# Transformer layer with two attention branches, paged cache and gated feed-forward

A Trainium2 kernel in Tile, and a series of changes to it. Each change is traced through the code, then its result is given.

The kernel runs 256 prompt tokens and 64 decode tokens through one layer: a norm, projections, a softmax branch and a stick-breaking branch, gates, an output projection, a feed-forward block and a final norm. Dense products split each float32 operand into a high and a low part and accumulate three matmuls per pair in PSUM, except for the decode rows of `v`, which stack both parts and take two. Attention is written as Python generators (`gen_prompt`, `gen_scores`, `gen_soft`, `gen_values`), which `merge` interleaves with projection generators so that TensorE has work while cache pages arrive by indirect DMA. Tiles of one tag share that tag's slots, and a new tile takes a slot only after every access to the slot's earlier tile. The waits between engines that the data needs come from the tracked reads and writes of each tile.

## The inputs

The reference program's inputs, by name, type and shape:

~~~text
x_prompt: float32 [1, 256, 1024]
x_sample: float32 [8, 8, 1024]
cache_moba_k: float32 [1, 80, 128, 8, 64]
cache_moba_v: float32 [1, 80, 128, 8, 64]
cache_sb_k: float32 [1, 80, 128, 8, 64]
cache_sb_v: float32 [1, 80, 128, 8, 64]
page_table: int32 [8, 8]
g_mix: float32 [1, 1024]
w_in: float32 [1, 1024, 5120]
w_branch_moba: float32 [1, 512, 1024]
w_branch_sb: float32 [1, 512, 1024]
w_out: float32 [1, 1024, 1024]
g_ffn: float32 [1, 1024]
w_ffn_gate: float32 [1, 1024, 2816]
w_ffn_up: float32 [1, 1024, 2816]
w_ffn_down: float32 [1, 2816, 1024]
g_final: float32 [1024]
~~~

## The kernel

This version passes the check below.

~~~python
import numpy as np
import concourse.bass as bass
import concourse.tile as tile
from concourse import mybir
F32 = mybir.dt.float32
F32R = mybir.dt.float32r
I32 = mybir.dt.int32
AF = mybir.ActivationFunctionType
ALU = mybir.AluOpType
AX = mybir.AxisListType
PSUM = bass.MemoryType.PSUM
P = 128
D = 1024
KD = 8
NP_ = 256
NS = 64
T = NP_ + NS
DEC_B, DEC_S = 8, 8
H, HD = 8, 64
HP = H // 2
FF = 2816
KF = FF // P
N_PAGES, PAGE = 8, 128
PAST = N_PAGES * PAGE
OWN = DEC_S
NCOL = OWN + PAST
EPS = 1e-6
NEG = -1e30
SCALE = 0.125
SB, TB, OB, DB = 1, 2, 2, 2
RB = 6
def r32(ap):
    return ap.bitcast(F32)
class Net:
    def __init__(self, nc, tc, I, O):
        self.nc, self.tc, self.I, self.O = nc, tc, I, O
        self.n = 0
    def uid(self, s):
        self.n += 1
        return f"{s}_{self.n}"
    def split(self, hi, lo, raw):
        self.nc.scalar.activation(hi, raw, AF.Copy)
        self.nc.vector.tensor_tensor(lo, raw, r32(hi), ALU.subtract)
    def weights(self, src, shape):
        nc = self.nc
        raw = self.wpool.tile([P, 1024], F32, name=self.uid("wr"), tag="wr", bufs=3)
        n = int(np.prod(shape))
        nc.sync.dma_start(raw[:, :n], src)
        hi = self.wpool.tile([P, 1024], F32R, name=self.uid("wh"), tag="wh", bufs=2)
        lo = self.wpool.tile([P, 1024], F32R, name=self.uid("wl"), tag="wl", bufs=2)
        self.split(hi[:, :n], lo[:, :n], raw[:, :n])
        if len(shape) == 2:
            return [t[:, :n].rearrange("p (a b) -> p a b", a=shape[0]) for t in (hi, lo)]
        return [t[:, :n].rearrange("p (a b c) -> p a b c", a=shape[0], b=shape[1]) for t in (hi, lo)]
    def acc(self, ps, pairs, first=True, last=True):
        nc = self.nc
        todo = []
        for (wh, wl), (xh, xl) in pairs:
            todo += [(wh, xh), (wh, xl), (wl, xh)]
        for i, (w, x) in enumerate(todo):
            nc.tensor.matmul(ps, w, x, start=first and i == 0, stop=last and i == len(todo) - 1)
    def dense_ps(self, cols=T):
        return self.pp.tile([P, cols], F32, name=self.uid("dps"), tag="d", bufs=DB)
    def constants(self):
        nc, I, c = self.nc, self.I, self.cpool
        self.idx_k = c.tile([P, DEC_B * N_PAGES], I32, name="idx_k")
        self.idx_v = c.tile([P, 2, DEC_B], I32, name="idx_v")
        pidx = c.tile([P, 2], I32, name="pidx")
        pt_k = c.tile([P, DEC_B * N_PAGES], I32, name="pt_k")
        pt_v = c.tile([P, DEC_B], I32, name="pt_v")
        pt = I["pt"]
        nc.sync.dma_start(pidx, I["c_pidx"])
        nc.sync.dma_start(pt_k, bass.AP(tensor=pt.tensor, offset=pt.offset, ap=[[0, P], [1, DEC_B * N_PAGES]]))
        nc.sync.dma_start(pt_v, bass.AP(tensor=I["ptT"].tensor, offset=I["ptT"].offset,
                                        ap=[[DEC_B, N_PAGES], [0, 16], [1, DEC_B]]))
        nc.vector.tensor_scalar(self.idx_k, pt_k, PAGE, None, op0=ALU.mult)
        nc.vector.tensor_tensor(self.idx_k, self.idx_k, pidx[:, 0:1].to_broadcast([P, DEC_B * N_PAGES]), ALU.add)
        for h in range(2):
            nc.vector.tensor_scalar(self.idx_v[:, h], pt_v, 32, h, op0=ALU.mult, op1=ALU.add)
            nc.vector.tensor_tensor(self.idx_v[:, h], self.idx_v[:, h], pidx[:, 1:2].to_broadcast([P, DEC_B]), ALU.add)
    def constants2(self):
        nc, I, c = self.nc, self.I, self.cpool
        self.ident = c.tile([P, P], F32, name="ident")
        self.ones = c.tile([P, P], F32, name="ones")
        self.cosr = c.tile([P, T], F32, name="cosr")
        self.sinr = c.tile([P, T], F32, name="sinr")
        self.rstd = c.tile([P, T], F32, name="rstd")
        self.rtok = c.tile([P, 4], F32, name="rtok")
        self.diag = c.tile([P, 2, P], F32, name="diag")
        self.small = c.tile([P, 24 + 2 * OWN + 4 + 1], F32, name="small")
        nc.sync.dma_start(self.small, I["c_small"])
        self.g_mix, self.g_ffn, self.g_fin = (self.small[:, 8 * i:8 * i + 8] for i in range(3))
        self.own_mask = [self.small[:, 24 + OWN * i:24 + OWN * (i + 1)] for i in range(2)]
        self.order = self.small[:, 24 + 2 * OWN:24 + 2 * OWN + 4]
        self.eps = self.small[:, 24 + 2 * OWN + 4:24 + 2 * OWN + 5]
        nc.vector.memset(self.ones, 1.0)
    def constants3(self):
        nc, I = self.nc, self.I
        nc.sync.dma_start(self.cosr, I["c_cos"])
        nc.sync.dma_start(self.sinr, I["c_sin"])
        nc.sync.dma_start(self.ident, I["c_ident"])
        nc.sync.dma_start(self.diag, I["c_diag"])
    def rms(self, sq, out):
        ps = self.dense_ps()
        for k in range(KD):
            self.nc.tensor.matmul(ps, self.ones, sq[:, k], start=k == 0, stop=k == KD - 1)
        self.rsqrt(ps, out)
    def rsqrt(self, ps, out):
        nc = self.nc
        v = self.stg.tile([P, T], F32, name=self.uid("ms"), tag="y", bufs=3)
        w = self.stg.tile([P, T], F32, name=self.uid("nw"), tag="y", bufs=3)
        nc.scalar.activation(out, ps, AF.Sqrt, bias=self.eps, scale=1.0 / D)
        nc.vector.tensor_scalar(v, ps, 1.0 / D, EPS, op0=ALU.mult, op1=ALU.add)
        nc.vector.reciprocal(out, out)
        nc.vector.tensor_mul(w, out, out)
        nc.vector.tensor_mul(w, w, v)
        nc.vector.tensor_scalar(w, w, -0.5, 1.5, op0=ALU.mult, op1=ALU.add)
        nc.vector.tensor_mul(out, out, w)
    def load_x(self):
        nc = self.nc
        xp = self.xpool
        self.xh = xp.tile([P, KD, T], F32R, name="xh")
        self.xl = xp.tile([P, KD, T], F32R, name="xl")
        self.xs = xp.tile([P, KD, P], F32R, name="xs")
        x = self.tmp0.tile([P, KD, T], F32, name="x0")
        sq = self.tmp0.tile([P, KD, T], F32, name="sq0")
        for g in range(4):
            s = slice(2 * g, 2 * g + 2)
            nc.sync.dma_start(x[:, s], self.I["x"][:, s])
        for k in range(KD):
            g = self.g_mix[:, k:k + 1]
            nc.scalar.activation(self.xh[:, k], x[:, k], AF.Copy, scale=g)
            nc.vector.scalar_tensor_tensor(self.xl[:, k], x[:, k], g, r32(self.xh[:, k]), op0=ALU.mult, op1=ALU.subtract)
        for k in range(KD):
            nc.gpsimd.tensor_tensor(sq[:, k], x[:, k], x[:, k], ALU.mult)
        nc.scalar.activation(self.xs[:, :, 0:NS], r32(self.xh[:, :, NP_:T]), AF.Copy)
        nc.vector.tensor_copy(self.xs[:, :, NS:P], r32(self.xl[:, :, NP_:T]))
        return sq
    def rstd_1(self, sq):
        nc = self.nc
        self.rms(sq, self.rstd)
        nc.vector.tensor_mul(self.cosr, self.cosr, self.rstd)
        nc.vector.tensor_mul(self.sinr, self.sinr, self.rstd)
    def rstd_tok(self):
        nc = self.nc
        ps = self.pp.tile([P, 512], F32, name=self.uid("tp"), tag="t", bufs=TB)
        for i in range(2):
            nc.tensor.transpose(ps[:, i * P:(i + 1) * P], self.rstd[:, i * P:(i + 1) * P], self.ident)
        nc.tensor.transpose(ps[:NS, 2 * P:3 * P], self.rstd[:, NP_:T], self.ident)
        nc.vector.tensor_copy(self.rtok[:, 0:2], ps[:, 0:2 * P:P])
        nc.vector.tensor_copy(self.rtok[0:NS, 2:3], ps[:NS, 2 * P:2 * P + 1])
        nc.scalar.activation(self.rtok[NS:P, 2:3], ps[:NS, 2 * P:2 * P + 1], AF.Copy)
    def project(self, f):
        w = self.weights(self.I["w_in"][f], (KD, P))
        ps = self.dense_ps()
        self.acc(ps, [((w[0][:, k], w[1][:, k]), (self.xh[:, k], self.xl[:, k])) for k in range(KD)])
        return ps
    def branch_tiles(self, br):
        t = {n: self.fpool.tile([P, HP, T], F32, name=f"{n}T{br}", tag="F5", bufs=6) for n in ("q", "k")}
        t["v"] = self.vpool.tile([P, 2, H * HD], F32, name=f"v{br}")
        t["vs"] = self.vpool.tile([P, H * HD], F32, name=f"vs{br}")
        t["o"] = self.opool.tile([P, HP, T], F32, name=f"oT{br}")
        self.nc.gpsimd.memset(t["vs"][NS:], 0.0)
        return t
    def qk_tile(self, br, which, hp, ps):
        nc = self.nc
        y = self.B[br]["qk"[which]][:, hp]
        if br == 0:
            rot = self.stg.tile([P, T], F32, name=self.uid("rot"), tag="rot", bufs=2)
            for q in range(4):
                s = q ^ 1
                nc.scalar.activation(rot[32 * q:32 * q + 32], ps[32 * s:32 * s + 32], AF.Copy)
            nc.vector.tensor_mul(y, ps, self.cosr)
            nc.vector.tensor_mul(rot, rot, self.sinr)
            nc.vector.tensor_add(y, y, rot)
        else:
            nc.vector.tensor_mul(y, ps, self.rstd)
        if which:
            nc.sync.dma_start(self.O[f"k{br}"][hp], y)
    def v_half(self, br, c):
        nc, t = self.nc, self.B[br]
        ws = [self.weights(self.I[f"w_v{br}"][c, kh], (4, 256)) for kh in range(2)]
        w = [(ws[k // 4][0][:, k % 4], ws[k // 4][1][:, k % 4]) for k in range(KD)]
        st = self.stg
        cs = slice(256 * c, 256 * c + 256)
        for i in range(2):
            ps = self.dense_ps(256)
            a = slice(i * P, i * P + P)
            self.acc(ps, [((self.xh[:, k, a], self.xl[:, k, a]), w[k]) for k in range(KD)])
            nc.scalar.activation(t["v"][:, i, cs], ps, AF.Copy, scale=self.rtok[:, i:i + 1])
        ps = self.dense_ps(256)
        for k in range(KD):
            for j in range(2):
                nc.tensor.matmul(ps, self.xs[:, k], w[k][j], start=k + j == 0, stop=k + j == KD)
        tmp = st.tile([NS, 256], F32, name=self.uid("vt"), tag="vt", bufs=1)
        nc.scalar.activation(tmp, ps[NS:P], AF.Copy, scale=self.rtok[NS:P, 2:3])
        nc.vector.scalar_tensor_tensor(t["vs"][:NS, cs], ps[:NS], self.rtok[:NS, 2:3], tmp, op0=ALU.mult, op1=ALU.add)
        if c:
            for i in range(2):
                nc.sync.dma_start(self.O[f"v{br}"][i * P:(i + 1) * P], t["v"][:, i])
            nc.sync.dma_start(self.O[f"v{br}"][NP_:], t["vs"][:NS])
    def gen_proj(self, br):
        self.B[br] = self.branch_tiles(br)
        for which, hp in [(w, h) for w in range(2) for h in range(HP)]:
            ps = self.project(16 * br // 2 + 4 * which + hp)
            yield 3.3
            self.qk_tile(br, which, hp, ps)
        for c in range(2):
            self.v_half(br, c)
            yield 6.9
    def gen_gate(self, br):
        for e in range(KD):
            n = 8 * br + e
            if n % HP == 0:
                self.gates.append(self.fpool.tile([P, HP, T], F32, name=f"gate{n // HP}", tag="F5", bufs=6))
            ps = self.project(16 + n)
            yield 3.3
            y = self.stg.tile([P, T], F32, name=self.uid("y"), tag="y", bufs=3)
            self.nc.vector.tensor_mul(y, ps, self.rstd)
            self.nc.scalar.activation(self.gates[n // HP][:, n % HP], y, AF.Sigmoid)
    def gen_prompt(self, br):
        nc, t, w = self.nc, self.B[br], self.work
        q, k = t["q"], t["k"]
        for u in range(2):
            a, sums = [], []
            for half in range(2):
                n = NP_ - half * P
                S = self.pp.tile([P, 2, 512], F32, name=self.uid("S"), tag="s", bufs=SB)
                for i in range(2):
                    for e in range(2):
                        r = slice(HD * e, HD * e + HD)
                        nc.tensor.matmul(S[:, e, i * n:(i + 1) * n], q[r, 2 * u + i, half * P:half * P + P],
                                         k[r, 2 * u + i, half * P:NP_], start=True, stop=True)
                z = w.tile([P, 2, 2, n], F32, name=self.uid("z"), tag=f"z{half}", bufs=1)
                Sv = S[:, :, :2 * n].rearrange("p e (i k) -> p e i k", i=2)
                dg = self.diag[:, br, None, :].to_broadcast([P, 2, P])
                for e in range(2):
                    nc.vector.tensor_tensor(z[:, e, :, 0:P], Sv[:, e, :, 0:P], dg, ALU.add)
                    if half == 0:
                        nc.scalar.activation(z[:, e, :, P:], Sv[:, e, :, P:], AF.Copy)
                zh = z.rearrange("p e i k -> p (e i) k")
                zf = z.rearrange("p e i k -> p (e i k)")
                yield 2.0
                if br == 0:
                    sm = w.tile([P, 16], F32, name=self.uid("sm"), tag="sm", bufs=2)
                    mx, sums, rs = sm[:, 0:4], sm[:, 4:8], sm[:, 8:12]
                    nc.vector.tensor_reduce(mx, zh, AX.X, ALU.max)
                    nc.vector.tensor_scalar(mx, mx, -SCALE, None, op0=ALU.mult)
                    for h in range(4):
                        nc.scalar.activation(zh[:, h], zh[:, h], AF.Exp, bias=mx[:, h:h + 1], scale=SCALE,
                                             accum_out=sums[:, h:h + 1])
                    nc.vector.reciprocal(rs, sums)
                    for h in range(4):
                        nc.vector.tensor_scalar(zh[:, h], zh[:, h], rs[:, h:h + 1], None, op0=ALU.mult)
                    a.append(zh)
                else:
                    s = w.tile([P, 4, n], F32, name=self.uid("s"), tag=f"s{half}", bufs=1)
                    kp = w.tile([P, 4, n], F32, name=self.uid("kp"), tag="s2", bufs=1)
                    nc.scalar.activation(kp.rearrange("p h k -> p (h k)"), zf, AF.Sigmoid, scale=-SCALE)
                    nc.scalar.activation(s.rearrange("p h k -> p (h k)"), zf, AF.Sigmoid, scale=SCALE)
                    nc.vector.memset(zh[:, :, 0:1], 1.0)
                    for h in range(4):
                        nc.vector.tensor_tensor_scan(zh[:, h, 1:], kp[:, h, :n - 1], self.zeros.to_broadcast([P, n - 1]),
                                                     initial=1.0, op0=ALU.mult, op1=ALU.add)
                    nc.vector.tensor_mul(s, s, zh)
                    a.append(s)
            yield 0.5
            pt0 = w.tile([P, 4, P], F32, name=self.uid("pt"), tag="pta", bufs=1)
            pt1 = w.tile([P, 4, 2, P], F32, name=self.uid("pt"), tag="ptb", bufs=1)
            for g in range(3):
                tp = self.pp.tile([P, 512], F32, name=self.uid("tp"), tag="t", bufs=TB)
                for i in range(4):
                    if g == 2:
                        src = a[0][:, i, 0:P]
                    else:
                        h, half = 2 * g + i // 2, i % 2
                        src = a[half][:, h, (1 - half) * P:(2 - half) * P]
                    nc.tensor.transpose(tp[:, i * P:(i + 1) * P], src, self.ident)
                if g == 2:
                    nc.vector.tensor_copy(pt0.rearrange("p h k -> p (h k)"), tp)
                else:
                    nc.scalar.activation(pt1[:, 2 * g:2 * g + 2].rearrange("p h a k -> p (h a k)"), tp, AF.Copy)
            yield 1.5
            po = self.pp.tile([P, 2, NP_], F32, name=self.uid("po"), tag="o", bufs=OB)
            for i in range(2):
                for kt in (1, 0):
                    for e in range(2):
                        h = 2 * e + i
                        r = slice(HD * e, HD * e + HD)
                        c0 = (2 * (2 * u + i) + e) * HD
                        mv = pt1[:, h].rearrange("p a k -> p (a k)") if kt else pt0[:, h]
                        nc.tensor.matmul(po[r, i, :NP_ if kt else P], t["v"][:, kt, c0:c0 + HD], mv,
                                         start=kt == 1, stop=kt == 0)
            nc.scalar.activation(t["o"][:, 2 * u:2 * u + 2, :NP_], po, AF.Copy)
            yield 1.5
    def load_k(self, br, b, half):
        raw = self.craw.tile([P, 4, 512], F32, name=self.uid("kr"), tag="cr", bufs=RB)
        for g in range(4):
            n = b * N_PAGES + half * 4 + g
            self.nc.gpsimd.indirect_dma_start(
                out=raw[:, g], out_offset=None, in_=self.I[f"ck{br}"],
                in_offset=bass.IndirectOffsetOnAxis(ap=self.idx_k[:, n:n + 1], axis=0))
        return raw
    def load_v(self, br, b, half):
        raw = self.craw.tile([P, 4, 512], F32, name=self.uid("vr"), tag="cr", bufs=RB)
        self.nc.gpsimd.indirect_dma_start(
            out=raw.rearrange("p a b -> p (a b)"), out_offset=None, in_=self.I[f"cv{br}"],
            in_offset=bass.IndirectOffsetOnAxis(ap=self.idx_v[:, half, b:b + 1], axis=0))
        return raw
    def gen_scores(self, br, u, box):
        nc, t = self.nc, self.B[br]
        QS = self.QS[u % 2]
        qbase = QS.rearrange("p a b -> p (a b)")
        for e in range(2):
            r = slice(HD * e, HD * e + HD)
            src = t["q"][r, :, NP_ + 16 * u:NP_ + 16 * u + 16].rearrange("p h (x q) -> p h x q", x=2)
            c = qbase[r, 8 * e:8 * e + 8]
            dst = bass.AP(tensor=c.tensor, offset=c.offset, ap=[list(c.ap[0]), [P + 16, HP], [64, 2], [1, 8]])
            if e:
                nc.scalar.activation(dst, src, AF.Copy)
            else:
                nc.vector.tensor_copy(dst, src)
        own = self.pp.tile([P, 512], F32, name=self.uid("own"), tag="t", bufs=TB)
        for hp in range(HP):
            nc.tensor.matmul(own[:, :16], QS[:, hp], t["k"][:, hp, NP_ + 16 * u:NP_ + 16 * u + 16],
                             start=hp == 0, stop=hp == HP - 1)
        zo = self.work.tile([P, OWN], F32, name=self.uid("zo"), tag="zo", bufs=2)
        for x in range(2):
            r = slice(64 * x, 64 * x + 64)
            nc.vector.tensor_tensor(zo[r], own[r, 8 * x:8 * x + 8], self.own_mask[br][r], ALU.add)
        S = self.pp.tile([P, 2, 512], F32, name=self.uid("S"), tag="s", bufs=SB)
        for half in range(2):
            raw = [self.load_k(br, 2 * u + x, half) for x in range(2)]
            for hp in range(HP):
                for x in range(2):
                    nc.tensor.matmul(S[64 * x:64 * x + 64, half], QS[:, hp, 64 * x:64 * x + 64],
                                     raw[x][:, :, hp * P:(hp + 1) * P], start=hp == 0, stop=hp == HP - 1)
                yield 0.9
        box["S"], box["zo"] = S, zo
    def gen_soft(self, br, u, box):
        nc, w = self.nc, self.work
        S, zo = box["S"].rearrange("p a b -> p (a b)"), box["zo"]
        p = w.tile([P, 8, N_PAGES, 16], F32, name=self.uid("p"), tag="p", bufs=1)
        pown = w.tile([P, P], F32, name=self.uid("pown"), tag="pown", bufs=2)
        nc.gpsimd.memset(pown, 0.0)
        owns = [(slice(64 * x, 64 * x + 64), slice(16 * u + 8 * x, 16 * u + 8 * x + 8)) for x in range(2)]
        if br == 0:
            st = w.tile([P, 32], F32, name=self.uid("st"), tag="st", bufs=2)
            g, v1, v2, nb, m = st[:, 0:4], st[:, 4:5], st[:, 5:9], st[:, 9:14], st[:, 14:19]
            sums, rs = st[:, 19:24], st[:, 24:25]
            Sb = S.rearrange("p (b k) -> p b k", b=4)
            nc.vector.tensor_reduce(g, Sb, AX.X, ALU.add)
            nc.vector.tensor_reduce(m[:, 1:5], Sb, AX.X, ALU.max)
            nc.vector.tensor_reduce(m[:, 0:1], zo, AX.X, ALU.max)
            nc.vector.memset(nb[:, 0:1], 0.0)
            nc.vector.tensor_reduce(v1, g, AX.X, ALU.min)
            nc.vector.scalar_tensor_tensor(v2, g, v1, self.order, op0=ALU.is_equal, op1=ALU.mult)
            nc.vector.tensor_reduce(v1, v2, AX.X, ALU.max)
            nc.vector.tensor_scalar(nb[:, 1:5], v2, v1, NEG, op0=ALU.is_equal, op1=ALU.mult)
            nc.vector.tensor_tensor(m, m, nb, ALU.add)
            nc.vector.tensor_reduce(v1, m, AX.X, ALU.max)
            nc.vector.tensor_scalar(nb, nb, v1, SCALE, op0=ALU.subtract, op1=ALU.mult)
            for i in range(4):
                nc.scalar.activation(
                    p[:, :, 2 * i:2 * i + 2].rearrange("p j g q -> p g j q"),
                    Sb[:, i].rearrange("p (g j q) -> p g j q", g=2, j=8),
                    AF.Exp, bias=nb[:, 1 + i:2 + i], scale=SCALE, accum_out=sums[:, 1 + i:2 + i])
            for r, cs in owns:
                nc.scalar.activation(pown[r, cs], zo[r], AF.Exp, bias=nb[r, 0:1], scale=SCALE, accum_out=sums[r, 0:1])
            nc.vector.tensor_reduce(rs, sums, AX.X, ALU.add)
            nc.vector.reciprocal(rs, rs)
            box["rs"] = rs
        else:
            s = w.tile([P, NCOL], F32, name=self.uid("s"), tag="s0", bufs=1)
            kp = w.tile([P, NCOL], F32, name=self.uid("kp"), tag="s2", bufs=1)
            z = w.tile([P, NCOL], F32, name=self.uid("z"), tag="z0", bufs=1)
            nc.scalar.activation(kp[:, :OWN], zo, AF.Sigmoid, scale=-SCALE)
            nc.scalar.activation(kp[:, OWN:], S, AF.Sigmoid, scale=-SCALE)
            nc.scalar.activation(s[:, :OWN], zo, AF.Sigmoid, scale=SCALE)
            nc.scalar.activation(s[:, OWN:], S, AF.Sigmoid, scale=SCALE)
            nc.vector.memset(z[:, 0:1], 1.0)
            nc.vector.tensor_tensor_scan(z[:, 1:], kp[:, :NCOL - 1], self.zeros.to_broadcast([P, NCOL - 1]), initial=1.0,
                                         op0=ALU.mult, op1=ALU.add)
            for j in range(2):
                a, d = (v[:, OWN:].rearrange("p (g j q) -> p j g q", g=N_PAGES, j=8)[:, 4 * j:4 * j + 4] for v in (s, z))
                nc.vector.tensor_mul(p[:, 4 * j:4 * j + 4], a, d)
            for r, cs in owns:
                nc.vector.tensor_mul(pown[r, cs], s[r, :OWN], z[r, :OWN])
        yield 0.0
        PT = []
        pf = p.rearrange("p j g q -> p j (g q)")
        for g in range(2):
            tp = self.pp.tile([P, 512], F32, name=self.uid("tp"), tag="t", bufs=TB)
            for i in range(4):
                nc.tensor.transpose(tp[:, i * P:(i + 1) * P], pf[:, 4 * g + i], self.ident)
            pt = w.tile([P, 4, P], F32, name=self.uid("pt"), tag=f"pt{g}", bufs=1)
            if g:
                nc.vector.tensor_copy(pt.rearrange("p j r -> p (j r)"), tp)
            else:
                nc.scalar.activation(pt.rearrange("p j r -> p (j r)"), tp, AF.Copy)
            PT += [pt[:, j] for j in range(4)]
        tp = self.pp.tile([P, 512], F32, name=self.uid("tp"), tag="t", bufs=TB)
        nc.tensor.transpose(tp[:, :P], pown, self.ident)
        pto = w.tile([P, P], F32, name=self.uid("pto"), tag="pto", bufs=1)
        nc.vector.tensor_copy(pto, tp[:, :P])
        box["PT"] = [pto] + PT
        yield 1.0
    def gen_values(self, br, u, box):
        nc, t, w = self.nc, self.B[br], self.work
        PT = box["PT"]
        po = self.pp.tile([P, 512], F32, name=self.uid("po"), tag="o", bufs=OB)
        vs = [[t["vs"]], [t["vs"]]]
        for j in range(9):
            if j % 4 == 1:
                for x in range(2):
                    raw = self.load_v(br, 2 * u + x, j // 4)
                    vs[x] += [raw[:, i] for i in range(4)]
            for x in range(2):
                nc.tensor.matmul(po[64 * x:64 * x + 64], PT[j][:, 64 * x:64 * x + 64], vs[x][j], start=j == 0, stop=j == 8)
            yield 0.9
        o = w.tile([P, 512], F32, name=self.uid("o"), tag="o", bufs=1)
        if br == 0:
            nc.scalar.activation(o, po, AF.Copy, scale=box["rs"])
        else:
            nc.scalar.activation(o, po, AF.Copy)
        tp = self.pp.tile([P, 512], F32, name=self.uid("tp"), tag="t", bufs=TB)
        for hp in range(HP):
            nc.tensor.transpose(tp[:, hp * P:(hp + 1) * P], o[:, hp * P:(hp + 1) * P], self.ident)
        for e in range(2):
            r = slice(HD * e, HD * e + HD)
            a = tp[r, 8 * e:8 * e + 8]
            src = bass.AP(tensor=a.tensor, offset=a.offset, ap=[list(a.ap[0]), [P + 16, HP], [64, 2], [1, 8]])
            dst = t["o"][r, :, NP_ + 16 * u:NP_ + 16 * u + 16].rearrange("p h (x q) -> p h x q", x=2)
            if e:
                nc.scalar.activation(dst, src, AF.Copy)
            else:
                nc.vector.tensor_copy(dst, src)
        yield 0.5
    def merge_branches(self):
        nc, I = self.nc, self.I
        m, y = self.mpool, self.stg
        oh = [m.tile([P, HP, T], F32R, name=f"oh{b}") for b in range(2)]
        ol = [m.tile([P, HP, T], F32R, name=f"ol{b}") for b in range(2)]
        for b in range(2):
            for hp in range(HP):
                self.split(oh[b][:, hp], ol[b][:, hp], self.B[b]["o"][:, hp])
        mh = m.tile([P, KD, T], F32R, name="mh")
        ml = m.tile([P, KD, T], F32R, name="ml")
        for e2 in range(KD // 2):
            w = [self.weights(I[f"w_b{b}"][e2], (2, HP, P)) for b in range(2)]
            for e in range(2):
                n = 2 * e2 + e
                u = []
                for b in range(2):
                    ps = self.dense_ps()
                    self.acc(ps, [((w[b][0][:, e, k], w[b][1][:, e, k]), (oh[b][:, k], ol[b][:, k])) for k in range(HP)])
                    v = y.tile([P, T], F32, name=self.uid("y"), tag="y", bufs=3)
                    gi = 8 * b + n
                    nc.vector.tensor_mul(v, ps, self.gates[gi // HP][:, gi % HP])
                    u.append(v)
                nc.vector.tensor_add(u[0], u[0], u[1])
                self.split(mh[:, n], ml[:, n], u[0])
        return mh, ml
    def out_proj(self, mh, ml):
        nc, I = self.nc, self.I
        q, y = self.qpool, self.stg
        self.x1 = x1 = q.tile([P, KD, T], F32, name="x1")
        self.x1h = xh = q.tile([P, KD, T], F32R, name="x1h")
        self.x1l = xl = q.tile([P, KD, T], F32R, name="x1l")
        self.rstd2 = rstd = q.tile([P, T], F32, name="rstd2")
        nc.sync.dma_start(x1, I["x"])
        psr = self.pp.tile([P, 512], F32, name="psr", tag="o", bufs=OB)
        for e in range(KD):
            w = self.weights(I["w_out"][e], (KD, P))
            ps = self.dense_ps()
            self.acc(ps, [((w[0][:, k], w[1][:, k]), (mh[:, k], ml[:, k])) for k in range(KD)])
            nc.vector.tensor_add(x1[:, e], ps, x1[:, e])
            g = self.g_ffn[:, e:e + 1]
            nc.scalar.activation(xh[:, e], x1[:, e], AF.Copy, scale=g)
            nc.vector.scalar_tensor_tensor(xl[:, e], x1[:, e], g, r32(xh[:, e]), op0=ALU.mult, op1=ALU.subtract)
            sq = y.tile([P, T], F32, name=self.uid("sq"), tag="y", bufs=3)
            nc.gpsimd.tensor_tensor(sq, x1[:, e], x1[:, e], ALU.mult)
            nc.tensor.matmul(psr[:, :T], self.ones, sq, start=e == 0, stop=e == KD - 1)
        self.rsqrt(psr[:, :T], rstd)
    def feed_forward(self):
        nc, I, y = self.nc, self.I, self.stg
        x1, xh, xl, rstd = self.x1, self.x1h, self.x1l, self.rstd2
        self.fh = self.ffpool.tile([P, KF, T], F32R, name="fh")
        self.fl = self.ffpool.tile([P, KF, T], F32R, name="fl")
        for f in range(KF):
            pss = []
            for i in range(2):
                w = self.weights(I["w_ff"][f, i], (KD, P))
                ps = self.dense_ps()
                self.acc(ps, [((w[0][:, k], w[1][:, k]), (xh[:, k], xl[:, k])) for k in range(KD)])
                pss.append(ps)
                if i == 0:
                    a = y.tile([P, T], F32, name=self.uid("a"), tag="y", bufs=3)
                    nc.vector.tensor_mul(a, ps, rstd)
                    s = y.tile([P, T], F32, name=self.uid("s"), tag="rot", bufs=2)
                    nc.scalar.activation(s, a, AF.Silu)
                    nc.vector.tensor_mul(s, s, rstd)
            v = y.tile([P, T], F32, name=self.uid("v"), tag="y", bufs=3)
            nc.vector.tensor_mul(v, pss[1], s)
            self.split(self.fh[:, f], self.fl[:, f], v)
        psr = self.pp.tile([P, 512], F32, name="psr2", tag="o", bufs=OB)
        for e in range(KD):
            ps = self.dense_ps()
            k0 = 0
            for kn in (8, 7, 7):
                w = self.weights(I["w_down"][e][:, k0:k0 + kn], (kn, P))
                self.acc(ps, [((w[0][:, k], w[1][:, k]), (self.fh[:, k0 + k], self.fl[:, k0 + k])) for k in range(kn)],
                         first=k0 == 0, last=k0 + kn == KF)
                k0 += kn
            nc.vector.tensor_add(x1[:, e], ps, x1[:, e])
            sq = y.tile([P, T], F32, name=self.uid("sq"), tag="y", bufs=3)
            nc.gpsimd.tensor_tensor(sq, x1[:, e], x1[:, e], ALU.mult)
            nc.tensor.matmul(psr[:, :T], self.ones, sq, start=e == 0, stop=e == KD - 1)
        self.rsqrt(psr[:, :T], rstd)
        for e in range(KD):
            nc.vector.scalar_tensor_tensor(x1[:, e], x1[:, e], self.g_fin[:, e:e + 1], rstd, op0=ALU.mult, op1=ALU.mult)
            if e % 2:
                nc.sync.dma_start(self.O["y"][:, e - 1:e + 1], x1[:, e - 1:e + 1])
    def build(self):
        from contextlib import ExitStack
        nc, tc = self.nc, self.tc
        self.B, self.gates = {}, []
        def drain(g):
            for _ in g:
                pass
        def merge(main, side, ratio):
            m = s = 0.0
            alive = True
            for c in main:
                m += c
                while alive and s < ratio * m:
                    try:
                        s += next(side)
                    except StopIteration:
                        alive = False
            while alive:
                try:
                    next(side)
                except StopIteration:
                    alive = False
        def chain(*gs):
            for g in gs:
                yield from g
        with ExitStack() as top:
            pool = lambda n, **k: tc.tile_pool(name=n, bufs=1, **k)
            self.pp = top.enter_context(pool("pp", space=PSUM))
            self.cpool = top.enter_context(pool("cpool"))
            self.wpool = top.enter_context(pool("wpool"))
            self.stg = top.enter_context(pool("stg"))
            self.fpool = top.enter_context(pool("fpool"))
            self.opool = top.enter_context(pool("opool"))
            with ExitStack() as mid:
                self.xpool = mid.enter_context(pool("xpool"))
                self.vpool = mid.enter_context(pool("vpool"))
                self.craw = mid.enter_context(pool("craw"))
                self.constants2()
                with pool("tmp0") as self.tmp0:
                    sq = self.load_x()
                    self.constants()
                    self.constants3()
                    self.rstd_1(sq)
                self.work = mid.enter_context(pool("work"))
                self.QS = [self.work.tile([P, HP, P], F32, name=f"QS{i}") for i in range(2)]
                self.zeros = self.work.tile([P, 1], F32, name="zeros")
                for q in self.QS:
                    nc.gpsimd.memset(q, 0.0)
                nc.gpsimd.memset(self.zeros, 0.0)
                self.rstd_tok()
                drain(self.gen_proj(0))
                boxes = [[{} for _ in range(4)] for _ in range(2)]
                scores, soft, values = ((lambda b, u, f=f: f(b, u, boxes[b][u]))
                                        for f in (self.gen_scores, self.gen_soft, self.gen_values))
                merge(chain(self.gen_prompt(0), scores(0, 0),
                            soft(0, 0), scores(0, 1), values(0, 0),
                            soft(0, 1), scores(0, 2), values(0, 1),
                            soft(0, 2), scores(0, 3), values(0, 2)),
                      self.gen_proj(1), 0.65)
                merge(chain(soft(0, 3), self.gen_prompt(1), scores(1, 0), values(0, 3),
                            soft(1, 0), scores(1, 1), values(1, 0),
                            soft(1, 1), scores(1, 2), values(1, 1),
                            soft(1, 2), scores(1, 3), values(1, 2),
                            soft(1, 3), values(1, 3)),
                      chain(self.gen_gate(0), self.gen_gate(1)), 0.7)
            with pool("qpool") as self.qpool:
                with pool("mpool") as self.mpool:
                    self.out_proj(*self.merge_branches())
                with pool("ffpool") as self.ffpool:
                    self.feed_forward()
def layouts(i):
    a = {}
    f = lambda x: np.ascontiguousarray(x)
    xp, xs = np.asarray(i["x_prompt"]), np.asarray(i["x_sample"])
    x = np.concatenate([xp[0, ::-1], xs[:, ::-1].reshape(NS, D)])
    a["x"] = f(x.T.reshape(KD, P, T).transpose(1, 0, 2))
    def tiles(w, k, n):
        return f(np.asarray(w).reshape(k, P, n, P).transpose(2, 1, 0, 3))
    w = np.asarray(i["w_in"])[0]
    cols = lambda lo, hi: tiles(w[:, lo:hi], KD, (hi - lo) // P)
    a["w_in"] = np.concatenate([cols(0, 1024), cols(1536, 2560), cols(3072, 5120)])
    for b, lo in ((0, 1024), (1, 2560)):
        v = w[:, lo:lo + 512].reshape(2, 4, P, 2, 256)
        a[f"w_v{b}"] = f(v.transpose(3, 0, 2, 1, 4))
    for b, n in ((0, "w_branch_moba"), (1, "w_branch_sb")):
        v = np.asarray(i[n])[0].reshape(HP, P, 4, 2, P)
        a[f"w_b{b}"] = f(v.transpose(2, 1, 3, 0, 4))
    a["w_out"] = tiles(np.asarray(i["w_out"])[0], KD, KD)
    a["w_ff"] = f(np.stack([tiles(np.asarray(i[n])[0], KD, KF) for n in ("w_ffn_gate", "w_ffn_up")], 1))
    a["w_down"] = tiles(np.asarray(i["w_ffn_down"])[0], KF, KD)
    for b, n in ((0, "moba"), (1, "sb")):
        k = np.asarray(i[f"cache_{n}_k"])[0, :, ::-1]
        pool = k.shape[0]
        k = k.reshape(pool, PAGE, HP, P).transpose(0, 3, 2, 1)
        a[f"ck{b}"] = f(k).reshape(pool * P, HP * PAGE)
        v = np.asarray(i[f"cache_{n}_v"])[0, :, ::-1]
        v = v.reshape(pool, 8, 16, H * HD).transpose(0, 2, 1, 3)
        a[f"cv{b}"] = f(v).reshape(pool * 32, 4 * H * HD)
    pt = np.asarray(i["page_table"])[:, ::-1]
    a["pt"] = f(pt)
    a["ptT"] = f(pt.T)
    gains = [np.asarray(g).reshape(KD, P).T for g in (i["g_mix"][0], i["g_ffn"][0], i["g_final"])]
    p = np.arange(P)
    c = np.arange(OWN)
    q = p % OWN
    own = [np.where(c[None] >= q[:, None], 0.0, NEG), np.where(c[None] > q[:, None], 0.0, NEG)]
    order = np.broadcast_to(np.arange(4.0, 0.0, -1.0), (P, 4))
    eps = np.full((P, 1), EPS)
    a["c_small"] = f(np.concatenate([*gains, *[v.astype(np.float32) for v in (*own, order, eps)]], 1))
    a["c_pidx"] = np.stack([p, p % 16 * 2], 1).astype(np.int32)
    a["c_ident"] = np.eye(P, dtype=np.float32)
    a["c_diag"] = np.stack([np.where(p[None] >= p[:, None], 0.0, NEG), np.where(p[None] > p[:, None], 0.0, NEG)], 1).astype(np.float32)
    pos = np.concatenate([np.arange(NP_ - 1, -1, -1), np.tile(PAST + np.arange(DEC_S - 1, -1, -1), DEC_B)]).astype(np.float32)
    half = HD // 2
    inv = (np.float32(10000.0) ** (-np.arange(half, dtype=np.float32) / np.float32(half))).astype(np.float32)
    ang = (pos[:, None] * inv[None]).astype(np.float32)
    j = p % half
    sign = np.where(p % HD < half, -1.0, 1.0).astype(np.float32)
    a["c_cos"] = f(np.cos(ang).T[j])
    a["c_sin"] = f(np.sin(ang).T[j] * sign[:, None])
    return a
OUTS = {
    "y": (P, KD, T),
    "k0": (HP, P, T), "v0": (T, H * HD), "k1": (HP, P, T), "v1": (T, H * HD),
}
def program(arrays):
    import concourse.bacc as bacc
    nc = bacc.Bacc("TRN2", target_bir_lowering=False, num_devices=1)
    I = {n: nc.dram_tensor(f"in_{n}", v.shape, mybir.dt.from_np(v.dtype), kind="ExternalInput").ap() for n, v in arrays.items()}
    O = {n: nc.dram_tensor(f"out_{n}", s, F32, kind="ExternalOutput").ap() for n, s in OUTS.items()}
    with tile.TileContext(nc) as tc:
        Net(nc, tc, I, O).build()
    return nc
def kernel(**inputs):
    from concourse.bass_utils import run_bass_kernel_spmd as run
    arrays = layouts(inputs)
    nc = program(arrays)
    r = run(nc, [{f"in_{n}": v for n, v in arrays.items()}], core_ids=[0]).results[0]
    y = np.asarray(r["out_y"]).transpose(1, 0, 2).reshape(D, T).T
    y_p = np.ascontiguousarray(y[:NP_][::-1]).reshape(1, NP_, D)
    y_s = np.ascontiguousarray(y[NP_:].reshape(DEC_B, DEC_S, D)[:, ::-1])
    rows_p, rows_s = [], []
    for n in ("k0", "v0", "k1", "v1"):
        v = np.asarray(r[f"out_{n}"])
        if n[0] == "k":
            v = v.reshape(H * HD, T).T
        rows_p.append(np.ascontiguousarray(v[:NP_][::-1]).reshape(1, 1, NP_, H, HD))
        rows_s.append(np.ascontiguousarray(v[NP_:].reshape(DEC_B, DEC_S, H * HD)[:, ::-1]).reshape(1, DEC_B, DEC_S, H, HD))
    return (y_p, y_s, *rows_p, *rows_s)
~~~

## The check

Each version is built for the chip and then run in the instruction-level simulator with its race detector on. The run must end, and the outputs must be finite and agree with the reference within bounds. A version can fail by a data race (a PSUM bank conflict among them), a semaphore race, a deadlock, NaN or inf, wrong values, a read of memory that it has not written, or a refusal by the build. The simulator fills memory that was never written with NaN and refuses most reads of bytes that still belong to an earlier tile. Tile gives a tile its slot at its first write; tiles of one tag take their slots in the order in which the code first writes them, while other ready work may be reordered; a deadlock over slots is found when the kernel is built.

## Change 1, to the kernel above

~~~diff
--- before.py
+++ after.py
@@ -29,6 +29,8 @@
 SCALE = 0.125
 SB, TB, OB, DB = 1, 2, 2, 2
 RB = 6
+WR, WB = 3, 3
+R0, R1 = 0.6, 1.0
 def r32(ap):
     return ap.bitcast(F32)
 class Net:
@@ -43,11 +45,11 @@
         self.nc.vector.tensor_tensor(lo, raw, r32(hi), ALU.subtract)
     def weights(self, src, shape):
         nc = self.nc
-        raw = self.wpool.tile([P, 1024], F32, name=self.uid("wr"), tag="wr", bufs=3)
+        raw = self.wpool.tile([P, 1024], F32, name=self.uid("wr"), tag="wr", bufs=WR)
         n = int(np.prod(shape))
         nc.sync.dma_start(raw[:, :n], src)
-        hi = self.wpool.tile([P, 1024], F32R, name=self.uid("wh"), tag="wh", bufs=2)
-        lo = self.wpool.tile([P, 1024], F32R, name=self.uid("wl"), tag="wl", bufs=2)
+        hi = self.wpool.tile([P, 1024], F32R, name=self.uid("wh"), tag="wh", bufs=WB)
+        lo = self.wpool.tile([P, 1024], F32R, name=self.uid("wl"), tag="wl", bufs=WB)
         self.split(hi[:, :n], lo[:, :n], raw[:, :n])
         if len(shape) == 2:
             return [t[:, :n].rearrange("p (a b) -> p a b", a=shape[0]) for t in (hi, lo)]
~~~

The change names the buffer counts of `weights`, keeps three slots for tag `wr`, raises `wh` and `wl` from two slots to three, and adds the constants `R0` and `R1`. Two things are to be checked: whether `wpool` at its new size fits in SBUF beside every pool open while `mid` is open, and whether each `hi` and `lo` tile keeps its slot until its last matmul in `v_half` and `merge_branches`.

Every tile of `wpool` is 1,024 four-byte words, so one slot takes 4,096 B per partition. Nine slots make 36,864 B where seven made 28,672. The other pools open in `mid` take 6,752 (`cpool`), 7,424 (`stg`), 30,720 (`fpool`), 10,240 (`opool`), 24,576 (`xpool`), 12,288 (`vpool`) and 49,152 B (`craw`). The sum is 178,016 B. The Trainium skill, page "SBUF — State Buffer", gives about 208 KiB usable, 212,992 B, which leaves about 34,976 B.

`work` opens after `tmp0` has closed. `QS0`, `QS1`, `ptb` and `p` take 12,288 B; `z0`, `s0` and `s2` 12,384; `z1`, `s1`, `pta`, `pt0`, `pt1` and `o` 12,288; `pown`, `pto`, `sm`, `zo`, `st` and `zeros` 2,016. That is 38,976 B, which is about 4,000 B more than remains.

`v_half` and `merge_branches` each keep two `weights` results live, and three slots of `wh` and `wl` hold two until their last matmuls. That place is sound, but the build cannot place `work`.

Verdict: the build refuses it.

Result: the version was refused by the build.

~~~text
ValueError: Not enough space for pool "work" with 38.0625 kb per partition, max_allocated=0 in MemoryType.SB. There was 34 kb per partition left
  Pool allocated at kernel.py:569
  line 662, in kernel: nc = program(arrays)
  line 657, in program: Net(nc, tc, I, O).build()
  line 551, in build: with ExitStack() as top:
~~~

## Change 2, to the kernel above

~~~diff
--- before.py
+++ after.py
@@ -408,34 +408,35 @@
     def gen_values(self, br, u, box):
         nc, t, w = self.nc, self.B[br], self.work
         PT = box["PT"]
-        po = self.pp.tile([P, 512], F32, name=self.uid("po"), tag="o", bufs=OB)
+        po = self.pp.tile([P, 256], F32, name=self.uid("po"), tag="o", bufs=OB)
         vs = [[t["vs"]], [t["vs"]]]
         for j in range(9):
             if j % 4 == 1:
                 for x in range(2):
                     raw = self.load_v(br, 2 * u + x, j // 4)
                     vs[x] += [raw[:, i] for i in range(4)]
-            for x in range(2):
-                nc.tensor.matmul(po[64 * x:64 * x + 64], PT[j][:, 64 * x:64 * x + 64], vs[x][j], start=j == 0, stop=j == 8)
-            yield 0.9
-        o = w.tile([P, 512], F32, name=self.uid("o"), tag="o", bufs=1)
+            for y in range(4):
+                x, c, r = y // 2, 256 * (y % 2), slice(32 * y, 32 * y + 32)
+                nc.tensor.matmul(po[r], PT[j][:, r], vs[x][j][:, c:c + 256], start=j == 0, stop=j == 8)
+            yield 0.5
+        o = w.tile([P, 256], F32, name=self.uid("o"), tag="o", bufs=1)
         if br == 0:
             nc.scalar.activation(o, po, AF.Copy, scale=box["rs"])
         else:
             nc.scalar.activation(o, po, AF.Copy)
         tp = self.pp.tile([P, 512], F32, name=self.uid("tp"), tag="t", bufs=TB)
-        for hp in range(HP):
-            nc.tensor.transpose(tp[:, hp * P:(hp + 1) * P], o[:, hp * P:(hp + 1) * P], self.ident)
-        for e in range(2):
-            r = slice(HD * e, HD * e + HD)
-            a = tp[r, 8 * e:8 * e + 8]
-            src = bass.AP(tensor=a.tensor, offset=a.offset, ap=[list(a.ap[0]), [P + 16, HP], [64, 2], [1, 8]])
-            dst = t["o"][r, :, NP_ + 16 * u:NP_ + 16 * u + 16].rearrange("p h (x q) -> p h x q", x=2)
-            if e:
-                nc.scalar.activation(dst, src, AF.Copy)
-            else:
-                nc.vector.tensor_copy(dst, src)
-        yield 0.5
+        for i in range(2):
+            nc.tensor.transpose(tp[:, i * P:(i + 1) * P], o[:, i * P:(i + 1) * P], self.ident)
+        for i in range(2):
+            for e in range(2):
+                r = slice(HD * e, HD * e + HD)
+                src = tp[r, i * P:(i + 1) * P].rearrange("p (x g h q) -> p g x h q", x=2, g=2, h=4)[:, :, :, 2 * i + e]
+                dst = t["o"][r, i::2, NP_ + 16 * u:NP_ + 16 * u + 16].rearrange("p g (x q) -> p g x q", x=2)
+                if e:
+                    nc.scalar.activation(dst, src, AF.Copy)
+                else:
+                    nc.vector.tensor_copy(dst, src)
+        yield 0.3
     def merge_branches(self):
         nc, I = self.nc, self.I
         m, y = self.mpool, self.stg
~~~

The change makes `gen_values` compute `po` as four 32-row blocks of 256 columns, and transposes and scatters the narrower `o` with new index patterns. Two things are to be checked: whether each block pairs its rows of `PT[j]` with the value columns of the same heads, and whether the slices of `tp` put each head, sample and query in its place in `t["o"]`.

`gen_scores` puts sample `x`, pair `hp`, parity `e`, query `q` at column 64x + 16hp + 8e + q, so with head h = 2hp + e, column 64x + 8h + q of each `PT[j]` belongs to head h. Block `y` takes columns 32y to 32y + 31: sample `y // 2`, heads 4(y % 2) to 4(y % 2) + 3. Its value slice starts at `256 * (y % 2)`, and at 64 columns per head it covers the same four heads. The PSUM page of the Trainium skill says that a starting matmul clears written-bits only in its bank and the 32-partition quadrants it writes, so the four groups of nine do not disturb each other.

Row 64x + 32g + 8k + q of `o` holds head 4g + k, with its values at columns 64k. Transpose `i` puts column block 2i + e on partitions 64e to 64e + 63, and the slice takes k = `2 * i + e`, the matching block. `i::2` visits pair i + 2g, whose parity-e head is 4g + 2i + e. Both views are 64 × 2 × 2 × 8, and column 16u + 8x + q is sample 2u + x.

Verdict: it passes the check.

Result: the version passed the check.

## Change 3, on top of change 2

~~~diff
--- before.py
+++ after.py
@@ -29,6 +29,7 @@
 SCALE = 0.125
 SB, TB, OB, DB = 1, 2, 2, 2
 RB = 6
+R0, R1 = 0.6, 1.0
 def r32(ap):
     return ap.bitcast(F32)
 class Net:
@@ -199,12 +200,13 @@
             for i in range(2):
                 nc.sync.dma_start(self.O[f"v{br}"][i * P:(i + 1) * P], t["v"][:, i])
             nc.sync.dma_start(self.O[f"v{br}"][NP_:], t["vs"][:NS])
-    def gen_proj(self, br):
+    def gen_qk(self, br):
         self.B[br] = self.branch_tiles(br)
         for which, hp in [(w, h) for w in range(2) for h in range(HP)]:
-            ps = self.project(16 * br // 2 + 4 * which + hp)
+            ps = self.project(8 * br + 4 * which + hp)
             yield 3.3
             self.qk_tile(br, which, hp, ps)
+    def gen_v(self, br):
         for c in range(2):
             self.v_half(br, c)
             yield 6.9
@@ -331,10 +333,10 @@
         S = self.pp.tile([P, 2, 512], F32, name=self.uid("S"), tag="s", bufs=SB)
         for half in range(2):
             raw = [self.load_k(br, 2 * u + x, half) for x in range(2)]
-            for hp in range(HP):
-                for x in range(2):
-                    nc.tensor.matmul(S[64 * x:64 * x + 64, half], QS[:, hp, 64 * x:64 * x + 64],
-                                     raw[x][:, :, hp * P:(hp + 1) * P], start=hp == 0, stop=hp == HP - 1)
+            for i in range(2):
+                for y in range(4):
+                    x, hp, r = y // 2, 2 * (y % 2) + i, slice(32 * y, 32 * y + 32)
+                    nc.tensor.matmul(S[r, half], QS[:, hp, r], raw[x][:, :, hp * P:(hp + 1) * P], start=i == 0, stop=i == 1)
                 yield 0.9
         box["S"], box["zo"] = S, zo
     def gen_soft(self, br, u, box):
@@ -572,21 +574,21 @@
                     nc.gpsimd.memset(q, 0.0)
                 nc.gpsimd.memset(self.zeros, 0.0)
                 self.rstd_tok()
-                drain(self.gen_proj(0))
                 boxes = [[{} for _ in range(4)] for _ in range(2)]
                 scores, soft, values = ((lambda b, u, f=f: f(b, u, boxes[b][u]))
                                         for f in (self.gen_scores, self.gen_soft, self.gen_values))
-                merge(chain(self.gen_prompt(0), scores(0, 0),
-                            soft(0, 0), scores(0, 1), values(0, 0),
+                drain(self.gen_qk(0))
+                merge(chain(scores(0, 0), self.gen_v(0),
+                            soft(0, 0), scores(0, 1), values(0, 0), self.gen_prompt(0),
                             soft(0, 1), scores(0, 2), values(0, 1),
                             soft(0, 2), scores(0, 3), values(0, 2)),
-                      self.gen_proj(1), 0.65)
-                merge(chain(soft(0, 3), self.gen_prompt(1), scores(1, 0), values(0, 3),
-                            soft(1, 0), scores(1, 1), values(1, 0),
+                      chain(self.gen_qk(1), self.gen_v(1)), R0)
+                merge(chain(soft(0, 3), scores(1, 0), values(0, 3),
+                            soft(1, 0), self.gen_prompt(1), scores(1, 1), values(1, 0),
                             soft(1, 1), scores(1, 2), values(1, 1),
                             soft(1, 2), scores(1, 3), values(1, 2),
                             soft(1, 3), values(1, 3)),
-                      chain(self.gen_gate(0), self.gen_gate(1)), 0.7)
+                      chain(self.gen_gate(0), self.gen_gate(1)), R1)
             with pool("qpool") as self.qpool:
                 with pool("mpool") as self.mpool:
                     self.out_proj(*self.merge_branches())
@@ -636,7 +638,7 @@
     a["c_diag"] = np.stack([np.where(p[None] >= p[:, None], 0.0, NEG), np.where(p[None] > p[:, None], 0.0, NEG)], 1).astype(np.float32)
     pos = np.concatenate([np.arange(NP_ - 1, -1, -1), np.tile(PAST + np.arange(DEC_S - 1, -1, -1), DEC_B)]).astype(np.float32)
     half = HD // 2
-    inv = (np.float32(10000.0) ** (-np.arange(half, dtype=np.float32) / np.float32(half))).astype(np.float32)
+    inv = (10000.0 ** (-np.arange(half, dtype=np.float64) / half)).astype(np.float32)
     ang = (pos[:, None] * inv[None]).astype(np.float32)
     j = p % half
     sign = np.where(p % HD < half, -1.0, 1.0).astype(np.float32)
~~~

The change splits `gen_proj` into `gen_qk` and `gen_v`, reorders the merged generators, computes `S` in 32-row blocks, and derives `inv` in float64. Two things are to be checked: whether the single `S` slot that `scores(0, 1)` fills can be released by `soft(0, 1)`, which the code places after `gen_prompt(0)`, and whether `QS` is zero in each block for the `hp` values now skipped.

Tag `s` has `SB` = 1 slot. After `scores(0, 0)` its code order is the `S` of `scores(0, 1)`, four `S` tiles of `gen_prompt(0)`, then that of `scores(0, 2)`. The first `gen_prompt(0)` write therefore waits for the reads in `soft(0, 1)`: two reductions over `Sb` and four `AF.Exp` activations. These write `st`, which has two slots, and `p`, whose earlier holder is read by the eight transposes of `soft(0, 0)`. Those transposes precede `gen_prompt(0)` in tag `t` as well. None of the reads needs a tile of `gen_prompt(0)`, and between these tiles the order of first writes binds only within a tag, so they can run ahead of it. The slot is released and no circle forms.

`QS` is set to zero and then written only at columns 64x + 16hp + 8e + q. Block `y` spans 32 columns, which hold pairs 2(y % 2) and 2(y % 2) + 1, exactly the `hp` of `i` = 0 and 1. The two skipped pairs have only zeros there. `gen_v(0)` still precedes `values(0, 0)` and `gen_prompt(0)`. It now takes `d` slots between a `project` of `gen_qk(1)` and the `qk_tile` that reads its `ps`; that read needs no later `d` tile, so it too can run ahead. `inv` becomes the nearest float32 to each frequency.

Verdict: it passes the check.

Result: the version passed the check.

## Change 4, on top of change 2

~~~diff
--- before.py
+++ after.py
@@ -331,10 +331,10 @@
         S = self.pp.tile([P, 2, 512], F32, name=self.uid("S"), tag="s", bufs=SB)
         for half in range(2):
             raw = [self.load_k(br, 2 * u + x, half) for x in range(2)]
-            for hp in range(HP):
-                for x in range(2):
-                    nc.tensor.matmul(S[64 * x:64 * x + 64, half], QS[:, hp, 64 * x:64 * x + 64],
-                                     raw[x][:, :, hp * P:(hp + 1) * P], start=hp == 0, stop=hp == HP - 1)
+            for i in range(2):
+                for y in range(4):
+                    x, hp, r = y // 2, 2 * (y % 2) + i, slice(32 * y, 32 * y + 32)
+                    nc.tensor.matmul(S[r, half], QS[:, hp, r], raw[x][:, :, hp * P:(hp + 1) * P], start=i == 0, stop=i == 1)
                 yield 0.9
         box["S"], box["zo"] = S, zo
     def gen_soft(self, br, u, box):
@@ -636,7 +636,7 @@
     a["c_diag"] = np.stack([np.where(p[None] >= p[:, None], 0.0, NEG), np.where(p[None] > p[:, None], 0.0, NEG)], 1).astype(np.float32)
     pos = np.concatenate([np.arange(NP_ - 1, -1, -1), np.tile(PAST + np.arange(DEC_S - 1, -1, -1), DEC_B)]).astype(np.float32)
     half = HD // 2
-    inv = (np.float32(10000.0) ** (-np.arange(half, dtype=np.float32) / np.float32(half))).astype(np.float32)
+    inv = (10000.0 ** (-np.arange(half, dtype=np.float64) / half)).astype(np.float32)
     ang = (pos[:, None] * inv[None]).astype(np.float32)
     j = p % half
     sign = np.where(p % HD < half, -1.0, 1.0).astype(np.float32)
~~~

The change computes `S` in `gen_scores` in four 32-row blocks with two `hp` products each, and derives the rotary frequencies `inv` in float64 before rounding to float32. Two things are to be checked: whether every nonzero column of `QS` for each `hp` lies in the block that multiplies it, and whether the angles from `inv` agree with the reference within bounds at the largest positions.

`gpsimd.memset` clears both `QS` tiles, and `gen_scores` writes them only through the pattern `[P + 16, HP], [64, 2], [1, 8]` from offset 8e. In slab `hp` that is columns 16hp + 8e + q and 64 more for the second sample. Block `y` reads columns 32y to 32y + 31: half `y // 2`, offsets 32(y % 2) to 32(y % 2) + 31. Pairs 2(y % 2) and 2(y % 2) + 1 fill those 32 columns, and they are the `hp` of `i` = 0 and 1, so every nonzero column is multiplied. Each block writes one 32-partition quadrant of one bank, so `start` at `i` = 0 leaves the other blocks' bits alone.

The exponents -j/32 are exact, and float64 rounded to float32 gives the nearest float32 to each frequency. `inv[0]` is 1, so its angles are exact. Every other entry is below 1 and within 2^-25 of its true value. The largest position is 1031, so the angle shifts by at most 3.1e-5 rad, about half the float32 spacing of 2^-14 between 512 and 1024. Cosine and sine move by no more than that.

Verdict: it passes the check.

Result: the version passed the check.
